# A change to a kernel

A Trainium2 kernel in Tile. Each change is traced through the code before it is run; then its result is given, and at the end why.

## The inputs

From the reference program:

~~~python
D_MODEL = 1024
BATCH = 1
SEQ = 256
DEPTH = 2
D_MIX = 2 * D_MODEL
SSD_WIDTH = D_MIX // 2
SSD_HEAD_DIM = 64
SSD_HEADS = SSD_WIDTH // SSD_HEAD_DIM
SSD_GROUPS = 2
SSD_STATE = 64
SSD_CONV = 4
SSD_CHUNK = 128
D_XBC = SSD_WIDTH + 2 * SSD_GROUPS * SSD_STATE
D_SSD_IN = SSD_WIDTH + D_XBC + SSD_HEADS
MLSTM_WIDTH = D_MIX // 4
MLSTM_HEAD_DIM = 128
MLSTM_HEADS = MLSTM_WIDTH // MLSTM_HEAD_DIM
MLSTM_CONV = 4
MLSTM_CHUNK = 128
D_MLSTM_IN = 2 * MLSTM_WIDTH + 2 * MLSTM_HEADS
RWKV_WIDTH = D_MIX // 4
RWKV_HEAD_DIM = 64
RWKV_HEADS = RWKV_WIDTH // RWKV_HEAD_DIM
RWKV_DECAY_RANK = 64
RWKV_AAA_RANK = 64
RWKV_GATE_RANK = 128
D_RWKV_IN = 3 * RWKV_WIDTH + RWKV_DECAY_RANK + RWKV_AAA_RANK + RWKV_GATE_RANK
D_IN = D_SSD_IN + D_MLSTM_IN + D_RWKV_IN
D_FF = 2816
FFN_HALF = 0.5
EPS = 1e-6
RWKV_GN_EPS = 64e-5
_first_inputs = first_inputs
_narrow_inputs = first_inputs
DEPTH_2 = 1
ATTN_WIDTH = D_MODEL // 2
CONV_WIDTH = D_MODEL - ATTN_WIDTH
HEAD_DIM = 64
CONV_K = 3
def setup_inputs(seed=0):
    out = dict(first_inputs(seed))
    for name, value in second_inputs(seed + 1).items():
        if name != "x":
            out[name + "_2"] = value
    return out
def setup_inputs(seed=0):
    import zlib
    import numpy as np
    out = dict(_drawn_inputs(seed))
    spreads = {}
    factors = {}
    for name, (base, spread) in spreads.items():
        noise = np.random.default_rng([zlib.crc32(name.encode()), seed]).standard_normal(out[name].shape)
        drawn = base * np.exp(spread * noise) if base else spread * noise
        out[name] = jnp.asarray(drawn.astype(out[name].dtype))
    for name, factor in factors.items():
        out[name] = (out[name] * factor).astype(out[name].dtype)
    return out
~~~

## The kernel

This version passes the check below. Parts that the changes do not touch are left out, as marked.

~~~python
import math
import re
from contextlib import ExitStack
import concourse.bass as bass
import concourse.tile as tile
from concourse import mybir
F32 = mybir.dt.float32
F32R = mybir.dt.float32r
I32 = mybir.dt.int32
AF = mybir.ActivationFunctionType
OP = mybir.AluOpType
AX = mybir.AxisListType
PSUM = bass.MemoryType.PSUM
T = 256
D = 1024
DT = D // 128
FF = 2816
FT = FF // 128
LAYERS = 2
EPS = 1e-6
GN_EPS = 64e-5
DECAY = math.exp(-0.5)
NEG = -1e30
RING = 40
WARM = 3
DENSE = 0.3
W_OUT = ((("rwkv0", "rwkv1"), (12, 13, 14, 15)), (("ssd",), (0, 1, 2, 3, 4, 5, 6, 7)), (("mlstm",), (8, 9, 10, 11)))
IN_TILES = (["wa", "gl"] + [f"{n}{j}" for n in "krv" for j in (0, 1)] + ["dtg"]
            + [f"{n}{j}" for n in "krv" for j in (2, 3)] + [f"xb{i}" for i in (8, 9, 0, 1, 2, 3, 4, 5, 6, 7)]
            + [f"z{i}" for i in range(8)] + [f"xm{i}" for i in range(4)] + [f"o{i}" for i in range(4)])
IN_INDEX = {n: i for i, n in enumerate(IN_TILES)}
N_BLOCKS = LAYERS * (2 * (2 * FT * DT + FT * DT) + len(IN_TILES) * DT + 16 * DT) \
    + (24 * DT + DT * DT + 2 * FT * DT + FT * DT)
N_CHUNKS = N_BLOCKS // 8
PARAMS = []
for _l in range(LAYERS):
    PARAMS += [(f"ffn1_norm{_l}", 8), (f"mix_norm{_l}", 8), (f"ffn2_norm{_l}", 8),
               (f"xb_w{_l}", 40), (f"xb_b{_l}", 10), (f"ssd_d{_l}", 8), (f"ssd_norm{_l}", 8),
               (f"xm_w{_l}", 16), (f"xm_b{_l}", 4), (f"mlstm_norm{_l}", 4), (f"dtg_b{_l}", 1),
               (f"a_log{_l}", 1), (f"mu{_l}", 14), (f"w0{_l}", 4), (f"a0{_l}", 4), (f"k_k{_l}", 4),
               (f"k_a{_l}", 4), (f"r_k{_l}", 4), (f"ln_w{_l}", 4), (f"ln_b{_l}", 4)]
PARAMS += [("final_norm", 8), ("c", 8), ("b_ada", 48), ("g_mix", 8), ("conv_w", 12), ("conv_b", 4),
           ("g_mixed", 8), ("g_ffn", 8), ("up_w", 132), ("up_b", 44), ("g_final", 8)]
PCOL = {}
_n = 0
for _name, _c in PARAMS:
    PCOL[_name] = _n
    _n += _c
N_PCOLS = _n
CONSTS = [("ident", 128), ("causal", 128), ("notcausal", 128), ("amask", 256), ("half16", 2), ("low16", 2), ("ident16", 256),
          ("seg64", 256), ("seg128", 256), ("segneg", 256), ("half", 2), ("blk2", 128), ("sign", 1)]
CCOL = {}
_n = 0
for _name, _c in CONSTS:
    CCOL[_name] = _n
    _n += _c
N_CCOLS = _n
def _program(tc, a, order, dbg=None):
    nc = tc.nc
    es = ExitStack()
    dbg = dbg or (lambda name, ap: None)
    V, S, G, PE = nc.vector, nc.scalar, nc.gpsimd, nc.tensor
    def pool(name, bufs=1, **kw):
        return es.enter_context(tc.tile_pool(name=name, bufs=bufs, **kw))
    const = pool("const")
    wp = pool("weights")
    act = pool("act")
    ps = pool("psum", 1, space=PSUM)
    dram = pool("dram", 1, space=bass.MemoryType.DRAM)
    x = const.tile([128, DT, T], F32, name="x")
    par = const.tile([128, N_PCOLS], F32, name="par")
    cst = const.tile([128, N_CCOLS], F32, name="cst")
    nc.sync.dma_start(par, a["par"])
    ones = const.tile([128, 1], F32, name="ones")
    V.memset(ones, 1.0)
    mhalf = const.tile([128, 1], F32, name="mhalf")
    V.memset(mhalf, -0.5)
    warm = act.tile([128, 512], F32, name="tmp", bufs=2)
    V.memset(warm, 0.0)
    p = ps.tile([128, 512], F32, name="st")
    for _ in range(WARM):
        PE.matmul(p, warm[:, 0:128], warm, start=True, stop=True)
    def P(name, j=0, n=1):
        c = PCOL[name] + j
        return par[:, c:c + n]
    def C(name, j=0, n=None):
        c = CCOL[name] + j
        return cst[:, c:c + (dict(CONSTS)[name] - j if n is None else n)]
    ident = C("ident")
    chunks = {}
    def chunk(ci):
        if ci in chunks or ci >= N_CHUNKS:
            return
        raw = wp.tile([128, 1024], F32, name="raw", bufs=3)
        nc.sync.dma_start(raw, a["ws"][ci])
        hi = wp.tile([128, 1024], F32R, name="whi", bufs=3)
        lo = wp.tile([128, 1024], F32R, name="wlo", bufs=3)
        S.copy(hi, raw)
        V.tensor_sub(lo, raw, hi.bitcast(F32))
        chunks[ci] = (hi, lo)
    def block(mat, l, k, m):
        i = len(order)
        order.append((mat, l, k, m))
        ci, b = divmod(i, 8)
        for c in range(ci, ci + 3):
            chunk(c)
        hi, lo = chunks[ci]
        if b == 7:
            del chunks[ci - 1 if ci - 1 in chunks else ci]
        return hi[:, b * 128:b * 128 + 128], lo[:, b * 128:b * 128 + 128]
    def mm(p, blk, xh, xl, start, stop):
        h, lo = block(*blk)
        PE.matmul(p, h, xh, start=start, stop=False, skip_group_check=True)
        PE.matmul(p, h, xl, start=False, stop=False, skip_group_check=True)
        PE.matmul(p, lo, xh, start=False, stop=stop, skip_group_check=True)
    def bank():
        return ps.tile([128, 2, T], F32, name="d", bufs=3)
    def dense(p, mat, l, m, K, xs, k0=0):
        for k in range(K):
            mm(p, (mat, l, k0 + k, m), xs[0][:, k], xs[1][:, k], k == 0, k == K - 1)
    def dense2(mat, l, ms, K, xs):
        p = bank()
        for i, m in enumerate(ms):
            dense(p[:, i], mat, l, m, K, xs)
        return p
    def group(mat, l, ms, K, xs, lead):
        pp = [bank(), bank()]
        def step(i, m, k):
            mm(pp[i // 2][:, i % 2], (mat, l, k, m), xs[0][:, k], xs[1][:, k], k == 0 and i % 2 == 0, k == K - 1)
        for i, m in enumerate(ms):
            for k in range(lead):
                step(i, m, k)
        for k in range(lead, K):
            for i, m in enumerate(ms):
                step(i, m, k)
        return pp
    def split(src, hi, lo):
        S.copy(hi, src)
        V.tensor_sub(lo, src, hi.bitcast(F32))
    def mps(shape=(128, 512), tag="m"):
        return ps.tile(list(shape), F32, name=tag, bufs=4 if tag == "m" else 1)
    def rsqrt(dst, m, n):
        G.tensor_tensor(dst, m, mhalf.to_broadcast([128, n]), op=OP.pow)
    def stat_rstd(accs, width, eps, chain=False):
# ... lines 145 to 151 left out
        m = act.tile([128, 2, 4], F32, name="stm", bufs=2)
        def root(c0, c1):
            rsqrt(m[:, 1, c0:c1], m[:, 0, c0:c1], c1 - c0)
        if chain:
# ... lines 156 to 162 left out
            V.tensor_mul(m[:, 1, 2:4], m[:, 1, 2:4], r)
        else:
            V.tensor_scalar(m[:, 0, :2 * n], p[:, :2 * n], 1.0 / width, eps, op0=OP.mult, op1=OP.add)
            root(0, 2 * n)
        out = []
        p2 = mps(tag="st")
        for i in range(n):
# ... lines 170 to 173 left out
            rb = act.tile([128, T], F32, name="rb", bufs=2)
# ... lines 175 to 177 left out
    def big(dtype=F32R):
        return act.tile([128, DT, T], dtype, name="big", bufs=4)
    def pair():
        return big(), big()
    def tmp():
        return act.tile([128, 2, T], F32, name="tmp", bufs=2)
    def new_acc():
        return act.tile([128, 2, T], F32, name="acc", bufs=2)
    def add_square(acc, js, src, gain=None):
        u = js[0] % 2
        a = acc[:, u:u + len(js)]
        sq = a if js[0] < 2 else tmp()[:, :len(js)]
        if gain:
            for i, j in enumerate(js):
                S.activation(sq[:, i], src[:, i], AF.Square, scale=P(gain, j))
        else:
            S.activation(sq, src, AF.Square)
        if js[0] >= 2:
            V.tensor_add(a, a, sq)
    OUTS = ((0, 1), (2, 3), (4, 5), (6,), (7,))
    def cut(t, js):
        return t[:, js[0]:js[-1] + 1]
    def gained(js, xg, gain):
        for j in js:
            S.activation(xg[0][:, j], x[:, j], AF.Copy, scale=P(gain, j))
        for j in js:
            V.scalar_tensor_tensor(xg[1][:, j], x[:, j], P(gain, j), xg[0][:, j].bitcast(F32),
                                   op0=OP.mult, op1=OP.subtract)
    def prep(js, acc, xg=None, gain=None):
        add_square(acc, js, cut(x, js))
        if gain:
            gained(js, xg, gain)
    def normalize(rb, gain):
        xn = pair()
        for j in range(0, DT, 2):
            n = tmp()
            for i in (j, j + 1):
                V.scalar_tensor_tensor(n[:, i - j], x[:, i], P(gain, i), rb, op0=OP.mult, op1=OP.mult)
            split(n, xn[0][:, j:j + 2], xn[1][:, j:j + 2])
        return xn
    def ffn(l, which, acc, xg, next_gain):
        with tc.tile_pool(name=f"ffn{which}{l}", bufs=1) as fp:
            gu, dn = f"ffn{which}_w_gate_up", f"ffn{which}_w_down"
            rb, = stat_rstd([acc], D, EPS)
            xn = normalize(rb, f"ffn{which}_norm{l}")
            hh = fp.tile([128, FT, T], F32R, name="hh")
            hl = fp.tile([128, FT, T], F32R, name="hl")
            for t in range(FT):
                if t in (0, 2):
                    pp = group(gu, l, (t, FT + t, t + 1, FT + t + 1), DT, xn if t else xg, 2 if t else 6)
                p = pp[t % 2] if t < 4 else dense2(gu, l, (t, FT + t), DT, xn)
                s = fp.tile([128, T], F32, name="s", bufs=2)
                h = fp.tile([128, T], F32, name="h", bufs=2)
                if t < 2:
                    g2 = fp.tile([128, T], F32, name="g2", bufs=2)
                    V.tensor_mul(g2, p[:, 0], rb)
                    S.activation(s, g2, AF.Silu)
                    V.tensor_mul(s, s, rb)
                else:
                    S.activation(s, p[:, 0], AF.Silu)
                V.tensor_mul(h, s, p[:, 1])
                split(h, hh[:, t], hl[:, t])
                if (l, which) == (LAYERS - 1, 2):
                    if t < 16:
                        ada_load(t)
                        ada(t)
                    else:
                        ada_load(t)
            if (l, which) == (LAYERS - 1, 2):
# ... lines 247 to 249 left out
            acc = new_acc()
            xg = new_acc() if last else pair()
            for js in OUTS:
                p = dense2(dn, l, js, FT, (hh, hl))[:, :len(js)]
                V.scalar_tensor_tensor(cut(x, js), p, 0.5, cut(x, js), op0=OP.mult, op1=OP.add)
                if last:
                    add_square(acc, js, cut(x, js))
                    add_square(xg, js, cut(x, js), "final_norm")
                else:
                    prep(js, acc, xg, next_gain)
        return acc, xg
    def conv_silu(p, raw, dst, w, b, js, taps):
        for i, j in enumerate(js):
            S.activation(dst[:, i], p[:, i], AF.Identity, bias=P(b, j), scale=P(w, j * taps + taps - 1))
        S.copy(raw, p)
        for i, j in enumerate(js):
            for k in range(taps - 2, -1, -1):
                d = taps - 1 - k
                V.scalar_tensor_tensor(dst[:, i, d:], raw[:, i, :T - d], P(w, j * taps + k), dst[:, i, d:],
                                       op0=OP.mult, op1=OP.add)
        S.activation(dst, dst, AF.Silu)
    def bc(ap, shape):
        return ap.to_broadcast(shape)
    def mixers(l, acc, xg):
        mx = ExitStack()
        mp = mx.enter_context(tc.tile_pool(name=f"mix{l}", bufs=1))
        def ring(*shape, dtype=F32):
            return mp.tile(list(shape), dtype, name="w2", bufs=RING)
        def weight(i):
            w = ring(128, 512)
            nc.sync.dma_start(w, a["small"][l, i])
            return w
        nka = mp.tile([128, 4], F32, name="nka")
        V.tensor_scalar(nka, P(f"k_a{l}", 0, 4), -1.0, None, op0=OP.mult)
        omm = mp.tile([128, 14], F32, name="omm")
        V.tensor_scalar(omm, P(f"mu{l}", 0, 14), -1.0, 1.0, op0=OP.mult, op1=OP.add)
        def shifted(src, dst, j):
            for i in range(2):
                S.activation(dst[:, i], src[:, i], AF.Copy, scale=omm[:, j + i:j + i + 1])
            raw = src
            if src.space == PSUM:
                raw = ring(128, 2, T)
                S.copy(raw, src)
            for i in range(2):
                V.scalar_tensor_tensor(dst[:, i, 1:], raw[:, i, :T - 1], P(f"mu{l}", j + i), dst[:, i, 1:],
                                       op0=OP.mult, op1=OP.add)
        def scaled(p):
            n = ring(128, 2, T)
            V.tensor_mul(n, p, bc(rb.unsqueeze(1), [128, 2, T]))
            return n
        rb, = stat_rstd([acc], D, EPS)
        xn = normalize(rb, f"mix_norm{l}")
        wagl = mp.tile([128, 2, T], F32, name="wagl")
        b = {"wagl": wagl, "wup": weight(0), "gup": weight(1), "nka": nka}
        pre = {}
        p, pre["k0"] = group("w_in", l, (0, 1, 2, 3), DT, xg, 6)
        shifted(scaled(p), wagl, 12)
        S.activation(wagl[0:64, 0], wagl[0:64, 0], AF.Tanh)
        S.activation(wagl[:, 1], wagl[:, 1], AF.Sigmoid)
        def w_in(name):
            kind, i = re.match(r"([a-z]+)(\d*)", name).groups()
            m = IN_INDEX[name]
            if kind == "dtg":
                p = bank()[:, 0]
                dense(p, "w_in", l, m, DT, xn)
                b["dg"] = ring(128, 2, T)[:, 0]
                S.activation(b["dg"], p, AF.Identity, bias=P(f"dtg_b{l}"))
                return
            i = int(i)
            js = (i, i + 1)
            if name == "r0":
                pre["r0"], pre["v0"] = group("w_in", l, (m, m + 1, m + 2, m + 3), DT, xn, 2)
            p = pre[name] if name in pre else dense2("w_in", l, (m, m + 1), DT, xn)
            if name == "k0":
                p = scaled(p)
            if kind in ("r", "k", "v"):
                b[name] = ring(128, 2, T)
                shifted(p, b[name], {"r": 0, "k": 4, "v": 8}[kind] + i)
            elif kind == "xm":
                b["xm", i // 2], b["xc", i // 2] = ring(128, 2, T), ring(128, 2, T)
                conv_silu(p, b["xm", i // 2], b["xc", i // 2], f"xm_w{l}", f"xm_b{l}", js, 4)
            elif kind == "o":
                b["so", i // 2] = ring(128, 2, T)
                S.activation(b["so", i // 2], p, AF.Sigmoid)
            elif kind == "z":
                if i == 0:
                    b["sz"] = big(F32)
                S.activation(b["sz"][:, i:i + 2], p, AF.Silu)
            else:
                if i == 8:
                    b["xs"] = big(F32)
                    b["bcT"] = ring(128, 2, T)
                dst = cut(b["xs"], js) if i < 8 else b["bcT"]
                conv_silu(p, ring(128, 2, T), dst, f"xb_w{l}", f"xb_b{l}", js, 4)
        nxt = []
        def w_out(js, ks, last):
            p = bank()[:, :len(js)]
            for u, j in enumerate(js):
                for i, k in enumerate(ks):
                    hi, lo = b["y", k]
                    mm(p[:, u], ("w_out", l, k, j), hi, lo, i == 0, i == len(ks) - 1)
            V.tensor_add(cut(x, js), cut(x, js), p)
            if last:
                if js[0] == 0:
                    nxt.extend((new_acc(), pair()))
                prep(js, *nxt, f"ffn2_norm{l}")
        work = [(n, (), DENSE * (8 if n == "dtg" else 16), lambda n=n: w_in(n)) for n in IN_TILES[2:]
                if n == "dtg" or int(n[-1]) % 2 == 0]
        for i, (need, ks) in enumerate(W_OUT):
            last = i == len(W_OUT) - 1
            for js in OUTS if last else ((0, 1), (2, 3), (4, 5), (6, 7)):
                work.append((None, need, DENSE * len(ks) * len(js), lambda js=js, ks=ks, last=last: w_out(js, ks, last)))
        weave(work, [rwkv(l, 0, mp, ring, b), rwkv(l, 1, mp, ring, b), gates(l, mp, ring, b),
                     ssd(l, mp, ring, b), mlstm(l, mp, ring, weight, b)])
        mx.close()
        return nxt
    def weave(work, gens):
        done, now = {}, 0.0
        chains = [[0.0, g, None] for g in gens]
        work = list(work)
        while work or chains:
            free = [c for c in chains if c[2] is None or c[2] in done]
            c = min(free, key=lambda c: max(c[0], done.get(c[2], 0.0))) if free else None
            if c:
                c[0] = max(c[0], done.get(c[2], 0.0))
            ready = work and all(n in done for n in work[0][1])
            if c and (not ready or c[0] <= now):
                c[2] = None
                try:
                    r = next(c[1])
                except StopIteration as e:
                    chains.remove(c)
                    done[e.value] = c[0]
                    continue
                if isinstance(r, str):
                    c[2] = r
                else:
                    c[0] += r
            else:
                name, need, cost, fn = work.pop(0)
                now = max([now] + [done[n] for n in need])
                fn()
                now += cost
                if name:
                    done[name] = now
    def rwkv(l, hf, mp, ring, b):
        hp = (2 * hf, 2 * hf + 1)
        wagl, wu, gu = b["wagl"], b["wup"], b["gup"]
        if hf:
            yield "v0"
        def two(name):
            return P(f"{name}{l}", 2 * hf, 2)
        sg, aa = ring(128, 2, T), ring(128, 2, T)
        pd, pa = mps(), mps()
        for j, h in enumerate(hp):
            PE.matmul(pd[:, j * T:(j + 1) * T], wu[0:64, h * 128:(h + 1) * 128], wagl[0:64, 0], start=True, stop=True)
            PE.matmul(pa[:, j * T:(j + 1) * T], wu[64:128, h * 128:(h + 1) * 128], wagl[64:128, 0], start=True, stop=True)
        for j, h in enumerate(hp):
            S.activation(sg[:, j], pd[:, j * T:(j + 1) * T], AF.Sigmoid, bias=P(f"w0{l}", h))
            S.activation(aa[:, j], pa[:, j * T:(j + 1) * T], AF.Sigmoid, bias=P(f"a0{l}", h))
        yield 2.0
        lc, pin = ring(128, 2, T), ring(128, 2, T)
        for j in range(2):
            V.tensor_tensor_scan(lc[:, j], C("seg64"), sg[:, j], 0.0, op0=OP.mult, op1=OP.add)
        V.tensor_sub(sg, lc, sg)
        pinv, pex = lc, sg
        S.activation(pin, lc, AF.Exp, scale=-DECAY)
        S.activation(pinv, lc, AF.Exp, scale=DECAY)
        S.activation(pex, sg, AF.Exp, scale=-DECAY)
        pc = mp.tile([128, 2, 4], F32, name="pc", bufs=2)
        V.tensor_copy(pc, pin[:, :, 63:T:64])
        yield 4.0
        yield f"k{2 * hf}"
        k2 = b[f"k{2 * hf}"]
        kk, sq = ring(128, 2, T), ring(128, 2, T)
        V.tensor_mul(kk, k2, bc(two("k_k").unsqueeze(2), [128, 2, T]))
        S.activation(sq, kk, AF.Square)
        pst = mps()
        for t in range(2):
            for j in range(2):
                c = (t * 2 + j) * 2
                PE.matmul(pst[:, c:c + 2], sq[:, j, t * 128:t * 128 + 128], C("half"), start=True, stop=True)
        yield 2.0
        st = mp.tile([128, 2, 8], F32, name="kkst", bufs=2)
        V.tensor_scalar(st[:, 0], pst[:, :8], 1e-12, None, op0=OP.max)
        rsqrt(st[:, 1], st[:, 0], 8)
        wide = ring(128, 8, 64)
        S.copy(wide, bc(st[:, 1].unsqueeze(2), [128, 8, 64]))
        yield 3.0
        p = mps()
# ... lines 440 to 443 left out
                          ident, start=True, stop=True)
        yield 1.0
        V.tensor_mul(kk, kk, p.rearrange("p (h t) -> p h t", h=2))
        for j, h in enumerate(hp):
            S.activation(sq[:, j], aa[:, j], AF.Identity, bias=b["nka"][:, h:h + 1], scale=P(f"k_a{l}", h))
        V.scalar_tensor_tensor(k2, sq, 1.0, k2, op0=OP.add, op1=OP.mult)
        V.tensor_mul(aa, kk, aa)
        yield 3.0
        yield f"r{2 * hf}"
        r2 = b[f"r{2 * hf}"]
        bk = [ring(128, 4, 2, 64) for _ in range(2)]
        qk = [ring(128, 4, 2, 64) for _ in range(2)]
        def slot(t, same):
            v = t.rearrange("p (g e) s i -> p g (e s) i", e=2)
            return v[:, :, 0:4:3, :] if same else v[:, :, 1:3, :]
        def c64(t):
            return t.rearrange("p (m e i) -> p m e i", m=2, e=2)
        for j in range(2):
            V.tensor_mul(slot(bk[j], True), c64(k2[:, j]), c64(pinv[:, j]))
            V.tensor_mul(slot(bk[j], False), c64(aa[:, j]), c64(pinv[:, j]))
            V.tensor_mul(slot(qk[j], True), c64(r2[:, j]), c64(pin[:, j]))
            V.tensor_mul(slot(qk[j], False), c64(kk[:, j]), c64(pex[:, j]))
            yield 1.5
        am = mp.tile([128, 4, 4, 128], F32, name="am", bufs=2)
        for j in range(2):
            pp = [mps(), mps()]
            for c in range(4):
                for e in range(2):
                    lo = slice(e * 64, e * 64 + 64)
                    PE.matmul(pp[e][:, c * 128:c * 128 + 128], bk[j][lo, c].rearrange("p s i -> p (s i)"),
                              qk[j][lo, c].rearrange("p s i -> p (s i)"), start=True, stop=True)
            for e in range(2):
                V.tensor_mul(am[:, 2 * j + e].rearrange("p (m e) i -> p m (e i)", e=2),
                             pp[e].rearrange("p (m i) -> p m i", m=2), bc(C("amask").unsqueeze(1), [128, 2, 256]))
            yield 2.0
        UH = (slice(64, 128), slice(0, 64))
        KKS = (1, 0)
        grp = [slice(32 * i, 32 * i + 32) for i in range(4)]
        ex, et, sub, cols = ring(128, 16, 2, 16), ring(128, 16, 2, 16), ring(128, 2, 16, 16), []
        G.memset(ex, 0.0)
        msk = C("half16")
        amv = am.rearrange("p h (m e) (s i) -> p (h m) e s i", e=2, s=2)
        for i, g in enumerate(grp):
            e = 1 - i // 2
            src = amv[g, :, e, KKS[e], 32 * (i % 2):32 * (i % 2) + 32].rearrange("p s (b i) -> p s b i", b=2)
            V.tensor_mul(ex[g, :, :, 0:8].rearrange("p i b s -> p s b i"), src,
                         bc(msk[g].unsqueeze(1).unsqueeze(3), [32, 8, 2, 16]))
        V.transpose(et.rearrange("p i b s -> p (i b s)"), ex.rearrange("p i b s -> p (i b s)"))
        N, X = sub[:, 0], sub[:, 1]
        V.tensor_add(N, et[:, :, 0], et[:, :, 1])
        G.tensor_copy(X, C("ident16").rearrange("p (i j) -> p i j", i=16))
        yield 3.0
        rk = sq
        V.tensor_mul(rk, r2, k2)
        rki = mp.tile([128, 2, 2], F32, name="rki", bufs=2)
        for j, h in enumerate(hp):
            V.tensor_scalar(rki[:, j], C("half"), P(f"r_k{l}", h), None, op0=OP.mult)
        pst = mps()
        for t in range(2):
            for j in range(2):
                c = (t * 2 + j) * 2
                PE.matmul(pst[:, c:c + 2], rk[:, j, t * 128:t * 128 + 128], rki[:, j], start=True, stop=True)
        bon = mp.tile([128, 8], F32, name="bon", bufs=2)
        V.tensor_copy(bon, pst[:, :8])
        yield 1.0
        bkn01, bkn2 = ring(128, 2, 2, 128), ring(128, 2, 128)
        bkn = [bkn01[:, 0], bkn01[:, 1], bkn2]
        for c in range(3):
            p = mps()
            for j in range(2):
                PE.transpose(p[:, j * 128:j * 128 + 128], bk[j][:, c].rearrange("p s i -> p (s i)"), ident)
            S.copy(bkn[c], p[:, :256].rearrange("p (h i) -> p h i", h=2))
            yield 1.0
        yield f"v{2 * hf}"
        v2 = b[f"v{2 * hf}"]
        uv = [ring(128, 2, 4, 64) for _ in range(2)]
        p = mps()
        for m in range(2):
            for j in range(2):
                PE.transpose(p[:, (m * 2 + j) * 128:(m * 2 + j) * 128 + 128], v2[:, j, m * 128:m * 128 + 128], ident)
        vb = ring(128, 8, 64)
        V.tensor_mul(vb, p.rearrange("p (g i) -> p g i", g=8), bc(bon.unsqueeze(2), [128, 8, 64]))
        for m in range(2):
            pv = p[:, m * 256:m * 256 + 256].rearrange("p (h i) -> p h i", h=4)
            S.copy(uv[m][0:64, 0], pv[0:64])
            S.copy(uv[m][64:128, 1], pv[64:128])
        yield 1.0
        tmp = mp.tile([128, 64], F32, name="tmp16", bufs=2)
        for j in range(15):
            sh = [128, 15 - j, j + 1]
            tv = tmp[:, :sh[1] * sh[2]].rearrange("p (i c) -> p i c", i=sh[1])
            V.tensor_mul(tv, bc(N[:, j + 1:, j:j + 1], sh), bc(X[:, j:j + 1, 0:j + 1], sh))
            V.tensor_sub(X[:, j + 1:, 0:j + 1], X[:, j + 1:, 0:j + 1], tv)
            if j % 3 == 2:
                yield 1.5
        Tm, TT = ring(128, 8, 64), ring(128, 8, 64)
        for dst, xv in ((Tm, X.rearrange("p i c -> p c i")), (TT, X)):
            G.memset(dst, 0.0)
            for h in range(2):
                S.activation(ex[:, :, h], xv, AF.Copy, scale=msk[:, h:h + 1])
            V.transpose(et.rearrange("p i b s -> p (i b s)"), ex.rearrange("p i b s -> p (i b s)"))
            for i, g in enumerate(grp):
                o = 32 * (i % 2)
                S.copy(dst[g, :, o:o + 32].rearrange("p s (b c) -> p s b c", b=2),
                       et[g, :, :, 0:8].rearrange("p c b s -> p s b c"))
            yield 2.0
        def abT(h, m, e):
            return am[UH[e], h, 2 * m + e, KKS[e] * 64:KKS[e] * 64 + 64]
        def g8(t):
            return t.rearrange("p (g i) -> p g i", g=8)
        for lev in range(2):
            Z = ring(128, 8, 64)
            G.memset(Z, 0.0)
            pz = mps()
            for g in range(8):
                for e in range(2):
                    PE.matmul(pz[UH[e], g * 64:g * 64 + 64], abT(g // 2, g % 2, e), Tm[UH[e], g], start=True, stop=True)
            yield 1.5
            if lev == 0:
                for u in range(2):
                    S.activation(Z[:, :, 32 * u:32 * u + 16], g8(pz)[:, :, 32 * u:32 * u + 16], AF.Copy,
                                 scale=C("low16", u, 1))
            else:
                for g in (grp[1], grp[3]):
                    S.copy(Z[g, :, 0:32], g8(pz)[g, :, 0:32])
            px, pt = mps() if lev < 1 else None, mps()
            for g in range(8):
                for e in range(2):
                    if lev < 1:
                        PE.matmul(px[UH[e], g * 64:g * 64 + 64], TT[UH[e], g], Z[UH[e], g], start=True, stop=True)
                    PE.matmul(pt[UH[e], g * 64:g * 64 + 64], Z[UH[e], g], TT[UH[e], g], start=True, stop=True)
            yield 2.0
            if lev < 1:
                V.tensor_sub(Tm, Tm, g8(px))
            V.tensor_sub(TT, TT, g8(pt))
            yield 1.0
        yn = ring(128, 2, 4, 64)
        s0 = None
        for c in range(4):
            m, e = divmod(c, 2)
            uh, vh = UH[e], UH[1 - e]
            kks, rs = KKS[e], 1 - KKS[e]
            w = slice(0, 256)
            def h4(t):
                return t[:, w].rearrange("p (h i) -> p h i", h=4)
            x1 = mps()
            if c:
                for j in range(2):
                    PE.matmul(x1[:, j * 128:j * 128 + 128], qk[j][:, c].rearrange("p s i -> p (s i)"), s0[:, j],
                              start=(j == 0), stop=False, skip_group_check=True)
            for h in range(4):
                PE.matmul(x1[uh, h * 64:h * 64 + 64], am[vh, h, c, kks * 64:kks * 64 + 64], uv[m][vh, e, h],
                          start=(c == 0 and h == 0), stop=True, skip_group_check=True)
            R = mp.tile([128, 4, 64], F32, name="R", bufs=2)
            S.copy(R[uh], h4(x1)[uh])
            yield 1.5
            x2 = mps()
            for h in range(4):
                PE.matmul(x2[uh, h * 64:h * 64 + 64], TT[uh, 2 * h + m], R[uh, h], start=True, stop=True)
            S.activation(uv[m][uh, e], h4(x2)[uh], AF.Copy, scale=-1.0)
            yield 1.5
            if c < 3:
                x3 = mps()
                for j in range(2):
                    PE.matmul(x3[:, j * 128:j * 128 + 128], bkn[c][:, j],
                              uv[m][:, e, 2 * j:2 * j + 2].rearrange("p h i -> p (h i)"), start=True, stop=True)
                sn = mp.tile([128, 2, 128], F32, name="S", bufs=2)
                x3v = x3[:, :256].rearrange("p (h i) -> p h i", h=2)
                if c:
                    V.tensor_add(sn, s0, x3v)
                    x3v = sn
                for j in range(2):
                    V.scalar_tensor_tensor(sn[:, j], x3v[:, j], pc[:, j, c:c + 1], C("blk2"), op0=OP.mult, op1=OP.mult)
                s0 = sn
                yield 1.5
            for h in range(4):
                PE.matmul(x1[vh, h * 64:h * 64 + 64], am[:, h, c, rs * 64:rs * 64 + 64], uv[m][:, e, h],
                          start=(c == 0 and h == 0), stop=True, skip_group_check=True)
            S.copy(yn[vh, m], h4(x1)[vh])
        yield 1.0
        yv = yn.rearrange("p m h i -> p (m h) i")
        lst = mp.tile([128, 4, 8], F32, name="lst", bufs=2)
        V.tensor_reduce(lst[:, 0], yv, AX.X, OP.add)
        V.tensor_scalar(lst[:, 0], lst[:, 0], 1.0 / 64, None, op0=OP.mult)
        V.tensor_tensor(yv, yv, bc(lst[:, 0].unsqueeze(2), [128, 8, 64]), op=OP.subtract)
        ysq = ring(128, 8, 64)
        S.activation(ysq, yv, AF.Square)
        V.tensor_reduce(lst[:, 1], ysq, AX.X, OP.add)
        V.tensor_scalar(lst[:, 2], lst[:, 1], 1.0 / 64, GN_EPS, op0=OP.mult, op1=OP.add)
        yield 3.0
        rsqrt(lst[:, 3], lst[:, 2], 8)
        yield 2.5
        V.tensor_tensor(yv, yv, bc(lst[:, 3].unsqueeze(2), [128, 8, 64]), op=OP.mult)
        yield 1.0
        p, pb, pg = mps(), mps(), mps()
        for j, h in enumerate(hp):
            for t in range(2):
                cols = slice(j * T + t * 128, j * T + t * 128 + 128)
                PE.transpose(p[:, cols], yn[:, t, 2 * j:2 * j + 2].rearrange("p h i -> p (h i)"), ident)
                c = (t * 2 + j) * 2
                PE.transpose(pb[:, cols], vb[:, c:c + 2].rearrange("p h i -> p (h i)"), ident)
            PE.matmul(pg[:, j * T:(j + 1) * T], gu[:, h * 128:(h + 1) * 128], wagl[:, 1], start=True, stop=True)
        o = ring(128, 2, T)
        for j, h in enumerate(hp):
            S.activation(o[:, j], p[:, j * T:(j + 1) * T], AF.Identity, bias=P(f"ln_b{l}", h), scale=P(f"ln_w{l}", h))
        V.tensor_add(o, o, pb.rearrange("p (h t) -> p h t", h=2))
        V.tensor_mul(o, o, pg.rearrange("p (h t) -> p h t", h=2))
        dbg(f"rw_y{l}_{hf}", o)
        yield 3.0
        publish(b, 12 + 2 * hf, o, ring)
        return f"rwkv{hf}"
    def publish(b, k, o, ring):
        yh, yl = ring(128, 2, T, dtype=F32R), ring(128, 2, T, dtype=F32R)
        split(o, yh, yl)
        for j in range(2):
            b["y", k + j] = yh[:, j], yl[:, j]
    def gates(l, mp, ring, b):
        yield "dtg"
        dg = b["dg"]
        e0, e1 = ring(128, 2, T), ring(128, 2, T)
        w = slice(0, 64)
        S.activation(e0[w, 0], dg[w], AF.Abs)
        S.activation(e0[w, 0], e0[w, 0], AF.Exp, scale=-1.0)
        V.tensor_scalar(e0[w, 1], e0[w, 0], 1.0, None, op0=OP.add)
        S.activation(e1[w, 0], e0[w, 1], AF.Ln)
        V.tensor_scalar(e1[w, 1], e0[w, 1], 1.0, None, op0=OP.subtract)
        V.tensor_sub(e0[w, 0], e0[w, 0], e1[w, 1])
        S.activation(e0[w, 1], e1[w, 0], AF.Exp, scale=-1.0)
# ... lines 672 to 680 left out
        na = mp.tile([16, 1], F32, name="na")
# ... lines 682 to 700 left out
        nat = mp.tile([128, 2, 128], F32, name="nat")
# ... lines 702 to 705 left out
        da = dram.tile([16, T], F32, name="da", bufs=2)
        dw = dram.tile([4, T + 1], F32, name="dw", bufs=2)
# ... lines 708 to 712 left out
    def mlstm(l, mp, ring, weight, b):
# ... lines 714 to 719 left out
        we0 = mp.tile([128, 4], F32, name="we0")
# ... lines 721 to 725 left out
        ISQ = 128 ** -0.5
# ... lines 727 to 750 left out
        we = mp.tile([128, 4], F32, name="we")
# ... lines 752 to 767 left out
        emt = mp.tile([128, 2, 4], F32, name="emt")
        S.activation(emt, nat[:, :, 64:68], AF.Exp, scale=-1.0)
        vw = ring(128, 4, 128)
        V.tensor_mul(vw, vn[0], bc(we.unsqueeze(2), [128, 4, 128]))
        cT = ring(128, 4, 128)
        cn = mp.tile([128, 4], F32, name="cn")
# ... lines 774 to 812 left out
        den = mp.tile([128, 4, 8], F32, name="den")
# ... lines 814 to 827 left out
        for q in range(2):
            p = mps()
            for j in range(2):
                h = 2 * q + j
                for c in range(2):
                    PE.matmul(p[:, j * T + c * 128:j * T + c * 128 + 128],
                              bc(den[:, 3, c * 4 + h:c * 4 + h + 1], [128, 128]), ident, start=True, stop=True)
            for j in range(2):
                V.scalar_tensor_tensor(np_[q][:, j], np_[q][:, j], P(f"mlstm_norm{l}", 2 * q + j),
# ... lines 837 to 841 left out
    def ssd(l, mp, ring, b):
# ... lines 843 to 851 left out
        for g in range(2):
            V.tensor_mul(cbm[:, :, g], pcb[g][:, :T].rearrange("p (c i) -> p c i", c=2),
                         bc(C("causal").unsqueeze(1), [128, 2, 128]))
        bn = mp.tile([128, 128], F32, name="bn")
        p = mps()
# ... lines 857 to 861 left out
        dte = mp.tile([128, 16], F32, name="dte")
        aend = mp.tile([128, 16], F32, name="aend")
# ... lines 864 to 868 left out
        for g in range(2):
            yield f"xb{4 * g + 2}"
            hs = slice(g * 8, g * 8 + 8)
            for c in range(2):
# ... lines 873 to 876 left out
                V.tensor_mul(xdt[c, g], p.rearrange("p (h i) -> p h i", h=8),
                             bc(nat[:, c, 96 + g * 8:104 + g * 8].unsqueeze(2), [128, 8, 64]))
                yield 1.5
            xde = ring(128, 8, 64)
            V.tensor_mul(xde, xdt[0, g], bc(dte[:, hs].unsqueeze(2), [128, 8, 64]))
            PE.matmul(pst[g * 64:g * 64 + 64, :], bn[:, g * 64:g * 64 + 64],
                      xde.rearrange("p h i -> p (h i)"), start=True, stop=True)
# ... lines 884 to 887 left out
        for q in range(2):
# ... lines 889 to 893 left out
            S.activation(t, t, AF.Exp)
            V.tensor_mul(t, t, bc(bcT[:, 1:2, 128:256], [128, 4, 128]))
            yield 2.0
        accs = [ring(128, 2, T), ring(128, 2, T)]
        for q in range(4):
# ... lines 899 to 902 left out
            for c in range(2):
# ... lines 904 to 907 left out
                S.activation(t, t, AF.Exp, scale=-1.0)
                V.tensor_mul(t, t, bc(cbm[:, c, g:g + 1], [128, 4, 128]))
                gd.append(t)
                yield 2.0
# ... lines 912 to 928 left out
            if q % 2 == 0:
                S.activation(accs[g], cut(xs, js), AF.Square)
            else:
                sq = ring(128, 2, T)
                S.activation(sq, cut(xs, js), AF.Square)
# ... lines 934 to 948 left out
    sc = const.tile([128, DT], F32, name="sc")
    mod = const.tile([128, 48], F32, name="mod")
    ada_ps, ada_w = {}, {}
    def ada_load(unit):
        if unit == 0:
            S.activation(sc, P("c", 0, 8), AF.Silu)
        w = ada_w[unit] = ada_w["pool"].tile([128, 4, T], F32, name="ada", bufs=8)
        nc.sync.dma_start(w, a["ada"][unit])
    def ada(unit):
# ... lines 958 to 966 left out
        row = ada_w["pool"].tile([128, T], F32, name="row")
# ... lines 968 to 974 left out
    def modulate(rb, gain, shift):
        xn = pair()
        for j in range(DT):
            n = tmp()[:, 0]
            V.scalar_tensor_tensor(n, x[:, j], gain[:, j:j + 1], rb, op0=OP.mult, op1=OP.mult)
            S.activation(xn[0][:, j], n, AF.Identity, bias=shift[:, j:j + 1])
            V.scalar_tensor_tensor(xn[1][:, j], n, shift[:, j:j + 1], xn[0][:, j].bitcast(F32),
                                   op0=OP.add, op1=OP.subtract)
        return xn
    def taps3(p, dst, raw, w, b, js):
        for i, j in enumerate(js):
            S.activation(dst[:, i], p[:, i], AF.Identity, bias=P(b, j), scale=P(w, 3 * j + 2))
        if raw is not p:
            S.copy(raw, p)
        for i, j in enumerate(js):
            for k in (1, 0):
                d = 2 - k
                V.scalar_tensor_tensor(dst[:, i, d:], raw[:, i, :T - d], P(w, 3 * j + k), dst[:, i, d:],
                                       op0=OP.mult, op1=OP.add)
    def second(acc, acc2):
        a1 = const.tile([128, 2, DT], F32, name="a1")
# ... lines 996 to 1000 left out
        with tc.tile_pool(name="attn", bufs=1) as mp:
            xn = modulate(rb2, a1[:, 0], mod[:, 0:8])
            for j in range(DT):
                V.scalar_tensor_tensor(x[:, j], x[:, j], P("final_norm", j), rb, op0=OP.mult, op1=OP.mult)
            dbg("x1", x)
            ab = mp.tile([128, 8, 384], F32, name="ab")
            nc.sync.dma_start(ab, a["abias"])
            mixed = [[mp.tile([128, 4, T], F32R, name=f"m{h}{i}") for h in "hl"] for i in range(2)]
            at, cv = (mp.tile([128, 4, T], F32, name=n) for n in ("at", "cv"))
            accs = [new_acc(), new_acc()]
            def proj(*ms):
                return dense2("w_in_2", 0, ms, DT, xn)
            pre = group("w_in_2", 0, (0, 4, 8, 9), DT, xn, 0)
            for i in range(4):
                qk = mp.tile([128, 2, T], F32, name="qk", bufs=2)
                S.copy(qk, proj(i, 4 + i) if i else pre[0])
                qT, kT = qk[:, 0], qk[:, 1]
                if i % 2 == 0:
                    vt = mp.tile([128, 2, T], F32, name="vt", bufs=2)
                    S.copy(vt, proj(8 + i, 9 + i) if i else pre[1])
                vT = vt[:, i % 2]
                pv = mps()
                for t in range(2):
                    PE.transpose(pv[:, t * 128:t * 128 + 128], vT[:, t * 128:t * 128 + 128], ident)
                vn = mp.tile([128, 2, 128], F32, name="vn", bufs=2)
                S.copy(vn, pv[:, :T].rearrange("p (t i) -> p t i", t=2))
                po = mps((128, T))
                for e in range(2):
# ... lines 1029 to 1033 left out
                    s = mp.tile([128, 384], F32, name="s", bufs=2)
                    V.scalar_tensor_tensor(s, p[:, :384], 64 ** -0.5, ab[:, h], op0=OP.mult, op1=OP.add)
                    st = mp.tile([128, 3, 2], F32, name="ast", bufs=2)
# ... lines 1037 to 1045 left out
                    sT = mp.tile([128, 384], F32, name="sT", bufs=2)
# ... lines 1047 to 1056 left out
            for i in (0, 2):
                js = (i, i + 1)
                raw = mp.tile([128, 2, T], F32, name="raw", bufs=2)
# ... lines 1060 to 1066 left out
            def mixed_norm(i):
                rb, = stat_rstd([accs[i]], 512, EPS)
                hi, lo = mixed[i]
                src = (at, cv)[i]
                for j in range(4):
                    V.scalar_tensor_tensor(src[:, j], src[:, j], P("g_mixed", 4 * i + j), rb, op0=OP.mult, op1=OP.mult)
                dbg(f"mixed{i}", src)
                for j in (0, 2):
                    split(src[:, j:j + 2], hi[:, j:j + 2], lo[:, j:j + 2])
            def half(p, js, i, first, last):
                for u, j in enumerate(js):
                    for k in range(4):
                        mm(p[:, u], ("w_out_2", 0, 4 * i + k, j), mixed[i][0][:, k], mixed[i][1][:, k],
                           first and u == 0 and k == 0, last and k == 3)
# ... lines 1081 to 1098 left out
        with tc.tile_pool(name="ffn_2", bufs=1) as fp:
            V.scalar_tensor_tensor(a1[:, 1], mod[:, 32:40], 1.0, P("g_ffn", 0, 8), op0=OP.add, op1=OP.mult)
            rb, = stat_rstd([acc], D, EPS)
            for u in range(40, 48):
                ada(u)
            xn = modulate(rb, a1[:, 1], mod[:, 24:32])
            hh = fp.tile([128, FT, T], F32R, name="hh")
            hl = fp.tile([128, FT, T], F32R, name="hl")
            for t in range(FT):
                if t == 0:
                    pp = group("w_up_2", 0, (0, FT, 1, FT + 1), DT, xn, 0)
                p = pp[t] if t < 2 else dense2("w_up_2", 0, (t, FT + t), DT, xn)
                vg = fp.tile([128, 2, T], F32, name="up", bufs=2)
                taps3(p, vg, fp.tile([128, 2, T], F32, name="raw", bufs=2), "up_w", "up_b", (t, FT + t))
# ... lines 1113 to 1138 left out
    for l in range(LAYERS):
        acc, xg = ffn(l, 1, acc, xg, f"mix_norm{l}")
        dbg(f"xa{l}", x)
        acc, xg = mixers(l, acc, xg)
        dbg(f"xb{l}", x)
        if l == LAYERS - 1:
            ada_w["pool"] = pool("ada")
        acc, xg = ffn(l, 2, acc, xg, f"ffn1_norm{l + 1}" if l + 1 < LAYERS else None)
        dbg(f"xc{l}", x)
    second(acc, xg)
    es.close()
def _consts():
# ... lines 1151 to 1162 left out
    c["seg64"] = np.tile((tt % 64 != 0).astype(float), (128, 1))
    c["seg128"] = np.tile((tt % 128 != 0).astype(float), (128, 1))
    c["segneg"] = np.tile(np.where(tt % 128 == 0, NEG, 0.0), (128, 1))
# ... lines 1166 to 1168 left out
    c["ident16"] = np.tile(np.eye(16).reshape(1, 256), (128, 1))
# ... lines 1170 to 1172 left out
def _alibi():
    import numpy as np
    i = np.arange(128)
    out = np.empty((128, 8, 384), np.float32)
    for h in range(8):
        slope = np.float32(2.0) ** np.float32(-(h + 1))
        for t, (c, w) in enumerate(((0, 128), (128, 256))):
            dist = (t * 128 + i[:, None] - np.arange(w)[None, :]).astype(np.float32)
            out[:, h, c:c + w] = np.where(dist >= 0, -slope * dist, np.float32(NEG))
    return out
def _cols(v):
    return v.reshape(-1, 128).T
# ... lines 1185 to 1221 left out
def _w_in(w):
    import numpy as np
    zxb, dt = w[:, 0:2304], w[:, 2304:2320]
    ml, rw = w[:, 2320:3352], w[:, 3352:]
    dtg = np.zeros((D, 128), np.float32)
    dtg[:, 0:16] = dt
    dtg[:, 64:68] = ml[:, 1024:1028]
    dtg[:, 32:36] = ml[:, 1028:1032]
    src = {"dtg": dtg, "wa": rw[:, 1536:1664], "gl": rw[:, 1664:1792]}
    for i in range(10):
        s = slice(i * 128, i * 128 + 128)
        if i < 8:
            src[f"z{i}"] = zxb[:, s]
        src[f"xb{i}"] = zxb[:, 1024:][:, s]
        if i < 4:
            src[f"r{i}"], src[f"k{i}"], src[f"v{i}"] = rw[:, s], rw[:, 512:][:, s], rw[:, 1024:][:, s]
            src[f"xm{i}"], src[f"o{i}"] = ml[:, s], ml[:, 512:][:, s]
    return np.concatenate([src[n] for n in IN_TILES], 1)
def _pack(inp, order):
    import numpy as np
    mats = {}
    for l in range(LAYERS):
        for n in ("ffn1_w_gate_up", "ffn1_w_down", "w_out", "ffn2_w_gate_up", "ffn2_w_down"):
            mats[n, l] = inp[n][l]
        mats["w_in", l] = _w_in(inp["w_in"][l])
    for n in ("w_in_2", "w_out_2", "w_up_2", "w_down_2"):
        mats[n, 0] = inp[n][0]
# ... lines 1249 to 1267 left out
_SHAPES = {
# ... lines 1269 to 1271 left out
def kernel(**inputs):
# ... lines 1273 to 1277 left out
    aps = {n: nc.dram_tensor(n, s, F32, kind="ExternalInput").ap() for n, s in _SHAPES.items()}
    aps["out"] = nc.dram_tensor("out", (128, DT, T), F32, kind="ExternalOutput").ap()
# ... lines 1280 to 1286 left out
~~~

## The check

Each version is built for the chip and then run in the instruction-level simulator with its race detector on. The run must end, and the outputs must be finite and agree with the reference within bounds. A version can fail by a data race, a semaphore race, a deadlock, NaN or inf, wrong values, a read of memory that it has not written, or a refusal by the build. The simulator fills memory that was never written with NaN and refuses most reads of bytes that still belong to an earlier tile. Tile gives a tile its slot at its first write; tiles of one tag take their slots in the order in which the code first writes them, while other ready work may be reordered; a deadlock over slots is found when the kernel is built. The race detector takes semaphore waits and drains, with what follows from them, as order. Queue order serves between TensorE's matmuls and transposes, except in the row-tile case below; on another engine it does not order a compute instruction's write after an earlier compute instruction's read, whatever the distance. It also counts as data races, when nothing orders them, two engines on one PSUM bank and 32-partition quadrant, reads included; two matmuls from different row tiles of one tiling mode into one bank and quadrant; and two Pool instructions in which different Q7 cores both read or both write the same 16 partitions, the cores being counted from each operand's start partition. A wait on an engine's compute instruction covers its earlier compute instructions. Most reads of SBUF or PSUM bytes last written under another tensor's name are refused, padding included.

## Change 1, to the kernel above

~~~diff
--- before.py
+++ after.py
@@ -25,8 +25,8 @@
 WARM = 3
 DENSE = 0.3
 W_OUT = ((("rwkv0", "rwkv1"), (12, 13, 14, 15)), (("ssd",), (0, 1, 2, 3, 4, 5, 6, 7)), (("mlstm",), (8, 9, 10, 11)))
-IN_TILES = (["wa", "gl"] + [f"{n}{j}" for n in "krv" for j in (0, 1)] + ["dtg"]
-            + [f"{n}{j}" for n in "krv" for j in (2, 3)] + [f"xb{i}" for i in (8, 9, 0, 1, 2, 3, 4, 5, 6, 7)]
+IN_TILES = (["wa", "gl"] + [f"{n}{i}" for n in "kr" for i in range(4)] + [f"v{i}" for i in range(4)] + ["dtg"]
+            + [f"xb{i}" for i in (8, 9, 0, 1, 2, 3, 4, 5, 6, 7)]
             + [f"z{i}" for i in range(8)] + [f"xm{i}" for i in range(4)] + [f"o{i}" for i in range(4)])
 IN_INDEX = {n: i for i, n in enumerate(IN_TILES)}
 N_BLOCKS = LAYERS * (2 * (2 * FT * DT + FT * DT) + len(IN_TILES) * DT + 16 * DT) \
@@ -317,8 +317,8 @@
                 return
             i = int(i)
             js = (i, i + 1)
-            if name == "r0":
-                pre["r0"], pre["v0"] = group("w_in", l, (m, m + 1, m + 2, m + 3), DT, xn, 2)
+            if m == 4:
+                pre[name], pre[IN_TILES[6]] = group("w_in", l, (m, m + 1, m + 2, m + 3), DT, xn, 2)
             p = pre[name] if name in pre else dense2("w_in", l, (m, m + 1), DT, xn)
             if name == "k0":
                 p = scaled(p)
@@ -381,7 +381,9 @@
                     chains.remove(c)
                     done[e.value] = c[0]
                     continue
-                if isinstance(r, str):
+                if isinstance(r, tuple):
+                    done[r[1]] = c[0]
+                elif isinstance(r, str):
                     c[2] = r
                 else:
                     c[0] += r
@@ -395,8 +397,6 @@
     def rwkv(l, hf, mp, ring, b):
         hp = (2 * hf, 2 * hf + 1)
         wagl, wu, gu = b["wagl"], b["wup"], b["gup"]
-        if hf:
-            yield "v0"
         def two(name):
             return P(f"{name}{l}", 2 * hf, 2)
         sg, aa = ring(128, 2, T), ring(128, 2, T)
@@ -479,7 +479,9 @@
         UH = (slice(64, 128), slice(0, 64))
         KKS = (1, 0)
         grp = [slice(32 * i, 32 * i + 32) for i in range(4)]
-        ex, et, sub, cols = ring(128, 16, 2, 16), ring(128, 16, 2, 16), ring(128, 2, 16, 16), []
+        ex, et = ring(128, 16, 2, 16), ring(128, 16, 2, 16)
+        if "N" not in b:
+            b["N"], b["X"] = ring(128, 2, 16, 16), ring(128, 2, 16, 16)
         G.memset(ex, 0.0)
         msk = C("half16")
         amv = am.rearrange("p h (m e) (s i) -> p (h m) e s i", e=2, s=2)
@@ -489,8 +491,8 @@
             V.tensor_mul(ex[g, :, :, 0:8].rearrange("p i b s -> p s b i"), src,
                          bc(msk[g].unsqueeze(1).unsqueeze(3), [32, 8, 2, 16]))
         V.transpose(et.rearrange("p i b s -> p (i b s)"), ex.rearrange("p i b s -> p (i b s)"))
-        N, X = sub[:, 0], sub[:, 1]
-        V.tensor_add(N, et[:, :, 0], et[:, :, 1])
+        N, X = b["N"], b["X"][:, hf]
+        V.tensor_add(N[:, hf], et[:, :, 0], et[:, :, 1])
         G.tensor_copy(X, C("ident16").rearrange("p (i j) -> p i j", i=16))
         yield 3.0
         rk = sq
@@ -528,14 +530,21 @@
             S.copy(uv[m][0:64, 0], pv[0:64])
             S.copy(uv[m][64:128, 1], pv[64:128])
         yield 1.0
-        tmp = mp.tile([128, 64], F32, name="tmp16", bufs=2)
-        for j in range(15):
-            sh = [128, 15 - j, j + 1]
-            tv = tmp[:, :sh[1] * sh[2]].rearrange("p (i c) -> p i c", i=sh[1])
-            V.tensor_mul(tv, bc(N[:, j + 1:, j:j + 1], sh), bc(X[:, j:j + 1, 0:j + 1], sh))
-            V.tensor_sub(X[:, j + 1:, 0:j + 1], X[:, j + 1:, 0:j + 1], tv)
-            if j % 3 == 2:
-                yield 1.5
+        yield ("done", f"N{hf}")
+        if hf == 0:
+            yield "inverse"
+        else:
+            yield "N0"
+            tmp = mp.tile([128, 128], F32, name="tmp16", bufs=2)
+            XX = b["X"]
+            for j in range(15):
+                sh = [128, 2, 15 - j, j + 1]
+                tv = tmp[:, :2 * sh[2] * sh[3]].rearrange("p (h i c) -> p h i c", h=2, i=sh[2])
+                V.tensor_mul(tv, bc(N[:, :, j + 1:, j:j + 1], sh), bc(XX[:, :, j:j + 1, 0:j + 1], sh))
+                V.tensor_sub(XX[:, :, j + 1:, 0:j + 1], XX[:, :, j + 1:, 0:j + 1], tv)
+                if j % 5 == 4:
+                    yield 2.0
+            yield ("done", "inverse")
         Tm, TT = ring(128, 8, 64), ring(128, 8, 64)
         for dst, xv in ((Tm, X.rearrange("p i c -> p c i")), (TT, X)):
             G.memset(dst, 0.0)
~~~

### Trace

1. The diff, hunk by hunk.
 - `IN_TILES` becomes wa, gl, k0-3, r0-3, v0-3, dtg, then xb, z, xm, o.
 - `w_in` fires its `group` at `m == 4` and fills `pre[name]` and `pre[IN_TILES[6]]` (tag `d`, 3 banks).
 - `weave` accepts a tuple and records `done[r[1]]`.
 - `rwkv` half 1 loses its initial `yield "v0"`.
 - `sub` becomes shared ring tiles `b["N"]` and `b["X"]`, one `[:, hf]` half each.
 - `N` and `X` are views of them.
 - The 15-step elimination runs once, in half 1, on both halves. `tmp16` doubles to 128 columns, and half 0 waits for `"inverse"`.

2. Weight order. Indices: wa 0, gl 1, k0 2, k2 4, r0 6, r2 8, v0 10, v2 12, dtg 14. The first `group` still takes (0,1,2,3), so `pre["k0"]` is k0 and k1. The new group takes (4,5,6,7), which is k2, k3, r0, r1, and `IN_TILES[6]` is "r0". `_w_in` concatenates by `IN_TILES`, so the host columns follow. The tile count is unchanged, and so is `N_BLOCKS`. The r0 bank is read in the very next work item, so at most two `d` banks are held. This closes.

3. Are the new operands legal and written? For j=0 the shape is [128,2,15,1], for j=7 [128,2,8,8], for j=14 [128,2,1,15]. Each has three free dims, as has the existing `ex` multiply over [32,8,2,16]. `tmp16` needs at most 2*8*8 = 128 columns, exactly its size. `N[:, hf]` is written by `V.tensor_add` and `X` by `G.tensor_copy` in each half, before that half yields its "N" mark. Half 1 also waits for `"N0"` before reading both halves. Row j of X is read while rows j+1 onward are written, so no element is overwritten too early. Values and coverage hold.

4. Can `weave` stall in Python? A tuple leaves `c[2]` as None, so the chain continues. Half 0 waits on "inverse", and half 1 waits only on k2, r2, v2 and N0, all of which arrive. No stall there.

5. Timing of the two chains, since the removed `yield "v0"` was what staggered them. Work costs 4.8 per pair: k0 done 4.8, k2 9.6, r0 14.4, r2 19.2, v0 24.0, v2 28.8, dtg 31.2.
 - Half 0: 2, 6, 8, 11, 12, 15, then r0: 16.5, 18, 20, 22, 25, 26, 27, 28, 29, v0: 30. It marks N0 at 30 and waits for "inverse".
 - Half 1: 2, 6, k2 at 9.6, 11.6, 14.6, 15.6, 18.6, r2 at 19.2, 20.7, 22.2, 24.2, 26.2, 29.2, 30.2, 31.2, 32.2, 33.2, v2: 34.2. Elimination yields after j=4, 9, 14: 36.2, 38.2, 40.2. It marks "inverse" at 40.2.
 Half 0 resumes at max(30, 40.2) = 40.2. From here both chains run identical yields from the same time: two of 2.0 (44.2), two levels of 4.5 (53.2), then the chunk loop. They stay in lockstep. The lines left out in the other chains cannot shift this, because each chain adds only its own costs.

6. PSUM tag `m`, 4 bufs, in lockstep. At a level, both chains hold px and pt, four tiles, but each is read by a `V.tensor_sub` that needs no later `m` tile, so they drain. In the chunk loop each chain holds `x1` across `x2` and `x3`, two tiles, leaving two. What `ssd` holds at that time is partly left out, so this stays open.

7. Ring tag `w2`, 40 slots. After "inverse" each half holds ex, et, Tm, TT, two qk, two bkn, two uv, vb and Z: 12, or 24 for both. With wup and gup that is 26, besides N and X briefly. The shares of `ssd` and `gates` are partly left out, so no total can be formed.

8. Small tags shared by both halves, with `bufs=2`. `am`, `pc`, `bon`, `rki`, `kkst` and `lst` take one tile per half, so two suffice. `R` is read by the x2 matmuls before the next one and drains. What of `sn = mp.tile([128, 2, 128], F32, name="S", bufs=2)`?
 - At c=0, `sn` is first written by `V.scalar_tensor_tensor(sn[:, j], x3v[:, j], ...)` and kept as `s0`.
 - At c=1, `V.tensor_add(sn, s0, x3v)` first writes a new `sn` while reading `s0`. One chain alone therefore needs two slots at that instruction.

9. Walk it with both chains, the chunk loop starting at 53.2. c=0: R copies at 53.2, x2 at 54.7, `sn` at 56.2 in each chain: S0 of one half and S0 of the other take slots 0 and 1. At 57.7 both run the c=1 `x1` matmuls, at 59.2 both x2. At 60.7 the first half reaches `V.tensor_add(sn, s0, x3v)` and needs a slot for S1.
 - Slot of its own S0: freed only after this same `tensor_add` has read it.
 - Slot of the other half's S0: its last reader is the other half's c=1 `tensor_add`, which first writes that half's S1.
 Tiles of one tag get their first writes in code order, so the other S1 cannot go before the first S1. Even if it did, it would meet the same full pair. Neither slot can be released.

10. Was this closed before? Old work gives v0 done at 14.4, k2 21.6, r2 26.4 and v2 31.2. Half 0 walks to 30 after its v0 stage, 37.5 after elimination, 41.5, then 50.5 at the chunk loop; its last `sn` is made at 62.5 and last read at 64.0. Half 1 starts at 14.4: 16.4, 20.4, 21.6, 23.6, 26.6, 27.6, 30.6, 33.6, 37.6, 40.6, 41.6, 44.6, 45.6, 53.1, 57.1, and enters its loop at 66.1. Its first `sn` comes after half 0's last use, so two slots sufficed. The stagger has gone in the new version.

11. Weighing. The reorder, the tuple protocol and the joint elimination are sound. Ring and PSUM totals remain partly unseen. The cycle on tag "S" follows from printed lines alone, for every layer: four live tiles are wanted at the c=1 step, two slots exist, and each release sits behind the blocked write. Slots are assigned when the kernel is built, so the forecast is a deadlock found there.

Verdict before the run: it deadlocks (chance of passing: 4 in 100).

### Result

The version deadlocked.

~~~text
DeadlockException: Deadlock detected!
Tile S_4106 (needed by I-4107, InstTensorTensor from kernel.py::622) is waiting for a slot of tag 'S' (without tag= or offset=, a tile's tag is its name) of pool 'mix0' (bufs=2); all of that tag's slots are held by S_3975, S_3981.
Tile d_4828 (needed by I-4835, InstMatmult from kernel.py::113) is waiting for a slot of tag 'd' (without tag= or offset=, a tile's tag is its name) of pool 'psum' (bufs=3); all of that tag's slots are held by d_4438, d_4571, d_4701.
Tile whi_4861 (needed by I-4863, InstTensorCopy from kernel.py::98) is waiting for a slot of tag 'whi' (without tag= or offset=, a tile's tag is its name) of pool 'weights' (bufs=3); all of that tag's slots are held by whi_4704, whi_4734, whi_4831.
Tile raw_5032 (needed by I-5033, InstDMACopy from kernel.py::95) is waiting for a slot of tag 'raw' (without tag= or offset=, a tile's tag is its name) of pool 'weights' (bufs=3); all of that tag's slots are held by raw_4859, raw_4930, raw_4984.
If the tiles on a line above must be live at the same time, raise bufs= for their tag or give some of them another tag.
  line 1290, in kernel: with tile.TileContext(nc) as tc:
~~~

## Trying a fix

Step 9 found it: `S_4106` is the c=1 `sn`, wanted by `I-4107`, the `V.tensor_add`, while `S_3975` and `S_3981` are both halves' S0. A repair must let each half keep one `S` tile; updating `s0` in place does so without more space.

~~~diff
--- before.py
+++ after.py
@@ -617,5 +617,5 @@
                     PE.matmul(x3[:, j * 128:j * 128 + 128], bkn[c][:, j],
                               uv[m][:, e, 2 * j:2 * j + 2].rearrange("p h i -> p (h i)"), start=True, stop=True)
-                sn = mp.tile([128, 2, 128], F32, name="S", bufs=2)
+                sn = s0 if c else mp.tile([128, 2, 128], F32, name="S", bufs=2)
                 x3v = x3[:, :256].rearrange("p (h i) -> p h i", h=2)
                 if c:
~~~

Each half now writes one `S` tile, so two slots hold both for the whole loop. The x1 matmuls that read the old state come earlier in code, so the in-place add waits for them, and the add and scaling are elementwise. No space is added. What stays open is a second cycle that the first one hid: in lockstep both halves hold `x1` in tag `m`, and `ssd` may hold more of its four banks; ring use is likewise partly unseen. Chance of passing: 77 in 100.

The patched version passed the check.

The run confirms the cure: `S` no longer deadlocks and no second fault shows. It settles nothing about the chip. Each half reuses one `S` tile, and the joint elimination stays. No order is added, since x3 already depends on the x1 matmuls that read `s0`. "must let each half keep one" is too strong, as three slots would also do. The forecast's doubt about `ssd` was a guess at left-out lines.

## Why change 1 failed

By the stated check and the message, a tile takes its slot at its first write and waits while its tag's slots are held. `V.tensor_add(sn, s0, x3v)` both writes the new state and last reads the old one. Before the change, half 0 last read its state at 64.0 in `weave` and half 1 first wrote one at 69.1, so two slots served.

On a chip. The build stops while the instructions are being ordered, so no program exists and nothing reaches a chip.

The trace in hindsight. The forecast before the first run was right. Step 9 decided it, with the times of step 5, and the recounted times hold, those of step 10 included.

Step 5 is false in its opening, that "the removed `yield "v0"` was what staggered them". In the old order half 1 waited for k2 until 21.6 and would have done so without that yield, since its two stages before k2 end at 6. What puts the two chains in step is the wait for `"inverse"`: half 0 resumes at the very time at which half 1 marks it, whenever half 1 started.

Step 7 is false in "Z: 12, or 24 for both. With wup and gup that is 26": `ex` and `et` are last read while `Tm` and `TT` are filled, before any `Z`, and `wu` is last read by the opening matmuls. Of the tiles listed there, that leaves 10 per half, 20 for both, 21 with `gup`.

Step 11 is false in "four live tiles are wanted": three are enough, since the first add frees its own old state. Its "for every layer" is neither shown nor refuted by the message, which names only `mix0`; the same lines and costs apply in both layers.

The doubts left open in steps 6 and 7 rested on left-out lines of `ssd` and, in step 7, of `gates`. The message lists neither `m` nor `w2` among the waiting tags, and the patched version, with both tags' slots as they were, passed.

To carry over. When a change makes two interleaved chains run in step, recount every tag they share: if each chain's new tile is first written by the instruction that last reads its old one, two chains need three slots, even where two sufficed while staggered. Updating the old tile in place brings the need down to one slot per chain.
